# A change to a kernel

A Trainium2 kernel in raw Bass. Each change is traced through the code before it is run; then its result is given, and at the end why.

## The inputs

From the reference program:

~~~python
D_MODEL = 1024
BATCH = 1
SEQ = 512
DEPTH = 2
GRID_W = 64
CTX_LEN = 256
NORM_EPS = 1e-6
HEAD_DIM = D_MODEL // 16
GLA_HEADS = 4
GLA_DV = HEAD_DIM
GLA_DK = HEAD_DIM // 2
GLA_GATE_RANK = 16
GLA_TAU = 16.0
GLA_CHUNK = 64
NAT_HEADS = 4
NAT_DH = HEAD_DIM
NAT_WIN_R = 8
NAT_WIN_C = 16
DIFF_HEADS = 4
DIFF_DH = HEAD_DIM
Q_BLOCK = 128
ROPE_BASE = 10000.0
PEER_HEADS = 8
PEER_NKEYS = 128
PEER_EXPERTS = PEER_NKEYS * PEER_NKEYS
PEER_QDIM = 128
PEER_HALF = PEER_QDIM // 2
PEER_TOPK = 16
PEER_TOKEN_BLOCK = 128
GLA_WIDTH = GLA_HEADS * GLA_DV
NAT_WIDTH = NAT_HEADS * NAT_DH
DIFF_WIDTH = DIFF_HEADS * 2 * DIFF_DH
MIX_WIDTH = GLA_WIDTH + NAT_WIDTH + DIFF_WIDTH
PROJ_SIZES = (GLA_HEADS * GLA_DK, GLA_HEADS * GLA_DK, GLA_WIDTH, GLA_WIDTH, GLA_GATE_RANK, GLA_GATE_RANK,
              NAT_WIDTH, NAT_WIDTH, NAT_WIDTH, DIFF_WIDTH, DIFF_WIDTH, DIFF_WIDTH)
PROJ_WIDTH = sum(PROJ_SIZES)
kernel_name = "hybrid_gla_natten_diffattn_peer_dit"
def setup_inputs(seed: int = 0) -> dict:
    key = jax.random.key(seed)
    ks = jax.random.split(key, 21)
    D = D_MODEL
    def nrm(k, shape, s):
        return jax.random.normal(k, shape, jnp.float32) * s
    return {
        "x": nrm(ks[0], (BATCH, SEQ, D), 1.0),
        "c": nrm(ks[1], (BATCH, D), 1.0),
        "ctx": nrm(ks[2], (BATCH, CTX_LEN, D), 1.0),
        "c_ctx": nrm(ks[3], (D,), 1.0),
        "ada_w": nrm(ks[4], (DEPTH, D, 6 * D), 0.5 * D ** -0.5),
        "ada_b": nrm(ks[5], (DEPTH, 6 * D), 0.01),
        "norm1_g": 1.0 + nrm(ks[6], (DEPTH, D), 0.02),
        "norm2_g": 1.0 + nrm(ks[7], (DEPTH, D), 0.02),
        "w_in": nrm(ks[8], (DEPTH, D, PROJ_WIDTH), D ** -0.5),
        "gla_gate_up": nrm(ks[9], (DEPTH, 2, GLA_GATE_RANK, GLA_HEADS * GLA_DK), GLA_GATE_RANK ** -0.5),
        "gla_gate_b": 1.0 + nrm(ks[10], (DEPTH, 2, GLA_HEADS * GLA_DK), 0.1),
        "gla_norm_g": 1.0 + nrm(ks[11], (DEPTH, GLA_WIDTH), 0.02),
        "nat_rpb": nrm(ks[12], (DEPTH, NAT_HEADS, 2 * NAT_WIN_R - 1, 2 * NAT_WIN_C - 1), 0.1),
        "diff_lambda": nrm(ks[13], (DEPTH, 4, DIFF_DH), 0.1),
        "diff_norm_g": 1.0 + nrm(ks[14], (DEPTH, DIFF_WIDTH), 0.02),
        "w_out": nrm(ks[15], (DEPTH, MIX_WIDTH, D), MIX_WIDTH ** -0.5),
        "peer_wq": nrm(ks[16], (DEPTH, D, PEER_HEADS * PEER_QDIM), D ** -0.5),
        "peer_subkeys": nrm(ks[17], (DEPTH, 2, PEER_NKEYS, PEER_HALF), PEER_HALF ** -0.5),
        "peer_u": nrm(ks[18], (DEPTH, PEER_EXPERTS, D), D ** -0.5),
        "peer_v": nrm(ks[19], (DEPTH, PEER_EXPERTS, D), PEER_HEADS ** -0.5),
        "final_g": 1.0 + nrm(ks[20], (D,), 0.02),
    }
def setup_inputs(seed=0):
    import zlib
    import numpy as np
    out = dict(_drawn_inputs(seed))
    spreads = {}
    factors = {'ada_b': 3.184,
     'norm1_g': 5.821,
     'norm2_g': 15.387,
     'gla_gate_b': 5.074,
     'gla_norm_g': 8.0,
     'nat_rpb': 8.0,
     'diff_lambda': 5.866,
     'diff_norm_g': 37.867,
     'final_g': 8.747}
    for name, (base, spread) in spreads.items():
        noise = np.random.default_rng([zlib.crc32(name.encode()), seed]).standard_normal(out[name].shape)
        drawn = base * np.exp(spread * noise) if base else spread * noise
        out[name] = jnp.asarray(drawn.astype(out[name].dtype))
    for name, factor in factors.items():
        out[name] = (out[name] * factor).astype(out[name].dtype)
    return out
~~~

## The kernel

This version passes the check below. Parts that the changes do not touch are left out, as marked.

~~~python
from contextlib import ExitStack
from math import exp as _exp
import numpy as np
import concourse.bass as bass
from concourse import mybir
ALU = mybir.AluOpType
ACT = mybir.ActivationFunctionType
F32 = mybir.dt.float32
U8 = mybir.dt.uint8
U32 = mybir.dt.uint32
AX_X = mybir.AxisListType.X
P = 128
D = 1024
KD = D // P
DEPTH = 2
SEQ, CTX = 512, 256
CT, LT = CTX // P, SEQ // P
NT = CT + LT
# ... lines 19 to 21 left out
GQ, GK, GV, GR, GG = 0, 128, 256, 512, 768
# ... lines 23 to 34 left out
ADA_PART = 2048
# ... lines 36 to 67 left out
    def sem(self, name):
        s = self.stack.enter_context(self.nc.semaphore(f"{self.name}_{name}"))
        self.sems.append(s)
        return s
    def sb(self, name, shape, dt=F32):
        return self.stack.enter_context(self.nc.sbuf_tensor(f"{self.name}_{name}", shape, dt))
# ... lines 74 to 93 left out
        self.eng, self.sem, self.count = eng, sem, 0
# ... lines 95 to 104 left out
def row_bcast(ap, n=P):
    return bass.AP(ap.tensor, ap.offset, [[0, n]] + [list(x) for x in ap.ap][-1:])
class Model:
    pass
def ada_strips(nc, m, acc, w, k):
    for strip in range(4):
        mm = nc.tensor.matmul(acc[32 * strip:32 * strip + 2], m.silu[:, :, k], w[:, 512 * strip:512 * strip + 512],
                              start=k == 0, stop=k == KD - 1)
    return mm
def ada_bias(eng, m, rows, part, sem):
    for strip in range(4):
        b = m.ada_b[0:1, ADA_PART * part + 512 * strip:ADA_PART * part + 512 * strip + 512]
        eng.dma_start(rows[32 * strip:32 * strip + 2], bass.AP(b.tensor, b.offset, [[0, 2], [1, 512]])).then_inc(sem, 16)
def ada_store(eng, m, rows, part, sem):
    for strip in range(4):
        at = ADA_PART * part + 512 * strip
        eng.dma_start(m.mods[0][:, at:at + 512], rows[32 * strip:32 * strip + 2]).then_inc(sem, 16)
def setup(nc, m):
    with Stage(nc, "setup") as st:
        w = st.sb("ada", [P, KD, ADA_PART])
        cond = st.sb("cond", [2 * KD, P])
        silu_rows = st.sb("silurows", [2 * KD, P])
        rows = st.sb("rows", [P, 512])
# ... lines 128 to 131 left out
        ada = [st.sem(f"ada{i}") for i in range(KD)]
        silu_ready, used, added, squared = st.sem("silu"), st.sem("used"), st.sem("added"), st.sem("squared")
        stored, padded, silu_tr, silu_col = (st.sem(x) for x in ("stored", "padded", "silutr", "silucol"))
        x_in, ctx_in = st.sem("xin"), st.sem("ctxin")
        with nc.Block() as block:
            @block.sync
            def _(sp):
# ... lines 139 to 142 left out
                for k in range(KD):
                    sp.dma_start(w[:, k], m.ada_w[0, k * P:(k + 1) * P, 0:ADA_PART]).then_inc(ada[k], 16)
                sp.wait_ge(added, 4)
                ada_store(sp, m, rows, 0, stored)
                sp.wait_ge(stored, 64)
            @block.scalar
            def _(act):
                ada_bias(act, m, rows, 0, biases)
# ... lines 151 to 168 left out
            def _(pe):
# ... lines 170 to 173 left out
                for k in range(KD):
                    pe.wait_ge(ada[k], 16)
                    ada_strips(nc, m, acc, w[:, k], k).then_inc(used, 1)
            @block.vector
            def _(dve):
                nc.vector.memset(m.pad[:], 0.0).then_inc(padded, 1)
                dve.wait_ge(silu_tr, 1)
                nc.vector.tensor_copy(m.silu[:].rearrange("p s k -> p (s k)"), tr[:, 0:2 * KD]).then_inc(silu_col, 1)
                dve.wait_ge(biases, 64)
                dve.wait_ge(used, KD)
                for strip in range(4):
                    row = rows[32 * strip:32 * strip + 2]
                    nc.vector.tensor_tensor(row, row, acc[32 * strip:32 * strip + 2], ALU.add).then_inc(added, 1)
def mod_row(m, l, ctx, which):
    return m.mods[l].rearrange("s (w d) -> s w d", w=6)[ctx, which]
def norm_modulate(nc, m, l, gain, which, t0, HT, st, block, ht, rows_of, H=None, after=None, squares=True):
# ... lines 190 to 194 left out
    rows, ssq, mean, root, inv = (st.sem(x) for x in ("mod_rows", "ssq", "mean", "root", "inv"))
    coef, hs, hb, trs, shifts = (st.sem(x) for x in ("coef", "hscaled", "h", "htr", "shifts"))
    ev0, ev1 = ht
    tiles = list(range(t0, NT))
# ... lines 199 to 201 left out
    def _(sp):
        sp.dma_start(g, row_bcast(gain)).then_inc(rows, 16)
        for s in streams:
            sp.dma_start(sc[:, s], row_bcast(mod_row(m, l, 1 - s, which + 1))).then_inc(rows, 16)
# ... lines 206 to 220 left out
    def _(dve):
        def coefficients():
            dve.wait_ge(rows, 16 * (1 + len(streams)))
            for s in streams:
                nc.vector.scalar_tensor_tensor(out=sc[:, s], in0=sc[:, s], scalar=1.0, in1=g,
                                               op0=ALU.add, op1=ALU.mult).then_inc(coef, 1)
# ... lines 227 to 229 left out
        nc.vector.tensor_scalar(stat[:, 1, t0:NT], m.ssq[:, t0:NT], 1.0 / D, EPS, ALU.mult, ALU.add).then_inc(mean, 1)
# ... lines 231 to 250 left out
    def _(pool):
        pool.wait_ge(shifts, 16 * len(streams))
        for i, t in enumerate(tiles):
            pool.wait_ge(hs, i + 1)
            b = i % 2 if own else t
            nc.gpsimd.tensor_tensor(h[:, b], h[:, b], sh[:, 0 if t < CT else 1], ALU.add).then_inc(hb, 1)
    @block.tensor
    def _(pe):
        for i, t in enumerate(tiles):
# ... lines 260 to 263 left out
            for k in range(KD):
                mm = nc.tensor.transpose(tr[:, i % 2, k // 4, (k % 4) * P:(k % 4 + 1) * P],
                                         h[:, i % 2 if own else t, k * P:(k + 1) * P], m.ident)
            mm.then_inc(trs, 1)
            if after is not None:
                after(pe, i)
def project(nc, m, l, HT, PR, scratch):
    last = l == DEPTH - 1
    first = l == 0
    WR, BANKS, AR = 2, 3, 2
    EARLY = min(NT - 1, BANKS)
    ADA_FROM, ADA_STEP, PARTS = NT + 2, 2, (1, 2)
    with Stage(nc, f"proj{l}") as st:
# ... lines 277 to 281 left out
        if first:
            ada, rows = st.sb("ada", [P, AR, ADA_PART]), st.sb("rows", [P, len(PARTS), 512])
            mod = st.ps("mod", [P, 512])
            adas = [st.sem(f"ada{i}") for i in range(AR)]
            biases, used, added, stored = (st.sem(x) for x in ("biases", "used", "added", "stored"))
        work = [(c, t) for c, (_, _, need) in enumerate(PROJ_CHUNKS) for t in range(NT) if need or not last or t >= CT]
        with nc.Block() as block:
            def product(pe, i):
# ... lines 290 to 298 left out
                for k in range(KD):
                    mm = nc.tensor.matmul(acc[:, i % BANKS, 0:wd], HT[:, k, t * P:(t + 1) * P], w[:, c % WR, k, 0:wd],
                                          start=k == 0, stop=k == KD - 1)
                mm.then_inc(prods, 1)
            def early(pe, i):
                if 0 < i <= EARLY:
# ... lines 305 to 317 left out
            def _(pe):
                for i in range(EARLY, len(work)):
                    product(pe, i)
                    n = ada_step(i)
                    if n < ADA_N:
                        pe.wait_ge(adas[n % AR], 16 * (n // AR + 1))
                        if n and n % KD == 0:
                            pe.wait_ge(added, 4 * (n // KD))
                        ada_strips(nc, m, mod, ada[:, n % AR], n % KD).then_inc(used, 1)
            @block.scalar
            def _(act):
                if not first:
                    return
                for p, part in enumerate(PARTS):
                    ada_bias(act, m, rows[:, p], part, biases)
                for n in range(ADA_N):
# ... lines 334 to 336 left out
                    act.dma_start(ada[:, n % AR], m.ada_w[0, k * P:(k + 1) * P, at:at + ADA_PART]).then_inc(adas[n % AR], 16)
                for p, part in enumerate(PARTS):
                    act.wait_ge(added, 4 * (p + 1))
                    ada_store(act, m, rows[:, p], part, stored)
                act.wait_ge(stored, 64 * len(PARTS))
            @block.vector
            def _(dve):
                for i, (c, t) in enumerate(work):
# ... lines 345 to 348 left out
                    if n < ADA_N and n % KD == KD - 1:
# ... lines 350 to 353 left out
                        for strip in range(4):
                            row = rows[32 * strip:32 * strip + 2, p]
                            nc.vector.tensor_tensor(row, row, mod[32 * strip:32 * strip + 2], ALU.add).then_inc(added, 1)
# ... lines 357 to 360 left out
def build(nc, a, out, stop=None, keep=None):
# ... lines 362 to 367 left out
    m.mods = nc.dram_tensor("mods", (DEPTH, 2, 6 * D), F32, kind="Internal").ap()
    m.rpb_pad = nc.dram_tensor("rpb_pad", (DEPTH * HEADS * 15, GRID_W, P), F32, kind="Internal").ap()
    with ExitStack() as ctx:
        def sb(name, shape, dt=F32):
            return ctx.enter_context(nc.sbuf_tensor(name, shape, dt))
        m.X = sb("X", [P, NT, D])
        m.silu = sb("silu", [P, 2, KD])
# ... lines 375 to 391 left out
def layer(nc, m, l, stop):
    t0 = CT if l == DEPTH - 1 else 0
    with nc.sbuf_tensor(f"Y{l}", [P, NT, D], F32) as Y:
        with nc.sbuf_tensor(f"PR{l}", [P, NT, PROJ], F32) as PR:
            with nc.sbuf_tensor(f"HT{l}", [P, KD, TOK], F32) as HT:
# ... lines 397 to 409 left out
def bcast(ap, at, n):
    dims = [list(x) for x in ap.ap]
    return bass.AP(ap.tensor, ap.offset, dims[:at] + [[0, n]] + dims[at:])
def stretch(ap, n):
    dims = [list(x) for x in ap.ap]
    assert dims[-1][1] == 1
    return bass.AP(ap.tensor, ap.offset, dims[:-1] + [[0, n]])
def gla(nc, m, l, PR, Y):
# ... lines 418 to 420 left out
    with ExitStack() as ctx:
        def sb(name, shape):
            return ctx.enter_context(nc.sbuf_tensor(f"gla{l}_{name}", shape, F32))
        QT, KT = sb("QT", [P, TOK]), sb("KT", [P, TOK])
        B = sb("B", [P, 2, NT, P + 1])
        QW = sb("QW", [P, 2, TOK])
        S = sb("S", [P, 2, NT, 256])
        gla_gates(nc, m, l, PR, QT, KT, B, QW, S, orders)
        gla_scores(nc, m, l, t0, PR, Y, QT, KT, B, QW, S, orders)
def gla_gates(nc, m, l, PR, QT, KT, B, QW, S, orders):
    with Stage(nc, f"gates{l}") as st:
# ... lines 432 to 446 left out
        with nc.Block() as block:
# ... lines 448 to 452 left out
            def _(pe):
                pe.wait_ge(small, 32)
                nc.tensor.transpose(acc[:, 0, 0:2], brow[:], m.small[0:2, 0:2]).then_inc(btr, 1)
                for t in range(NT):
# ... lines 457 to 462 left out
                    for d in range(2):
                        mm = nc.tensor.transpose(tr[0:16, t % 2, (2 + d) * P:(3 + d) * P],
                                                 PR[:, t, GG + 16 * d:GG + 16 * d + 16], m.ident)
                    mm.then_inc(trs, 1)
# ... lines 467 to 513 left out
            def _(dve):
# ... lines 515 to 526 left out
                for d in range(2):
                    dve.wait_ge(zs, d + 1)
                    nc.vector.tensor_scalar(g[:, d], Z[:, d, 0:TOK], bcol[:, d:d + 1], None, ALU.add).then_inc(zbs, 1)
                for d in range(2):
# ... lines 531 to 533 left out
                    for t in range(NT):
                        ins = nc.vector.tensor_tensor_scan(B[:, d, t, 1:P + 1], ones[:], g[:, d, t * P:(t + 1) * P], 0.0,
                                                           ALU.mult, ALU.add)
# ... lines 537 to 548 left out
                for i, (d, n) in enumerate(steps):
# ... lines 550 to 553 left out
                    link(nc.vector.scalar_tensor_tensor(out=S[:, d, n + 1], in0=S[:, d, n], scalar=tot[:, d, t:t + 1],
                                                        in1=U[:, d], op0=ALU.mult, op1=ALU.add))
def level_half(ap, s, half):
    return ap.rearrange("p (n a s) -> p n a s", a=2, s=s)[:, :, half]
def gla_scores(nc, m, l, t0, PR, Y, QT, KT, B, QW, S, orders):
    tiles = [(d, t) for d in range(2) for t in range(t0, NT)]
    n_dir = NT - t0
    BANKS = 6
    OPERANDS_AT = 1
    with Stage(nc, f"glascore{l}") as st:
# ... lines 564 to 567 left out
        A = st.sb("A", [P, 2, HEADS, P])
        levels = A[:].rearrange("p b h i -> p (b h) i")
        sc = st.ps("sc", [P, BANKS, 512])
        O = st.ps("O", [P, 2, 512])
# ... lines 572 to 575 left out
        with nc.Block() as block:
# ... lines 577 to 583 left out
            def _(act):
# ... lines 585 to 590 left out
                def expand(n):
# ... lines 592 to 596 left out
                    for h, rows in enumerate(head_rows):
                        nc.scalar.activation(Q[rows, n % 2, NLEV - 1, h], QT[rows, t * P:(t + 1) * P], ACT.Copy)
                    act.wait_ge(qf, n + 1)
                    for h, rows in enumerate(head_rows):
                        ins = nc.scalar.activation(Q[rows, n % 2, 0:NLEV - 1, h], QF[rows], ACT.Copy)
# ... lines 602 to 625 left out
            def _(pe):
                def output(n):
# ... lines 628 to 631 left out
                    nc.tensor.matmul(O[:, n % 2, 0:256], QW[:, d, t * P:(t + 1) * P], S[:, d, orders[d].index(t)],
                                     start=True, stop=False, skip_group_check=True)
                    for h in range(HEADS):
                        mm = nc.tensor.matmul(O[:, n % 2, 64 * h:64 * h + 64], A[:, n % 2, h], PR[:, t, GV + 64 * h:GV + 64 * h + 64],
                                              start=False, stop=h == HEADS - 1, skip_group_check=True)
                    mm.then_inc(outs, 1)
# ... lines 638 to 654 left out
            def _(dve):
# ... lines 656 to 672 left out
                def evacuate(n):
                    d, t = tiles[n]
                    if d == 1:
# ... lines 676 to 678 left out
                        nc.vector.tensor_tensor(Y[:, t, 0:256], Y[:, t, 0:256], O[:, n % 2, 0:256], ALU.add).then_inc(ev1, 1)
# ... lines 680 to 716 left out
def attention(nc, m, l, PR, Y, kind):
# ... lines 718 to 729 left out
    first_wide = wide.index(1)
    with Stage(nc, f"{kind}{l}") as st:
        QT, KT = st.sb("QT", [P, CQ, 2, TOK]), st.sb("KT", [P, CQ, TOK])
        E = st.sb("E", [P, 2, maps, TOK])
        AT = st.sb("AT", [P, 2, TOK])
        stat = st.sb("stat", [P, 3, 16])
        S = st.ps("S", [P, 2, 1024])
        tr = st.ps("tr", [P, 2, 512])
        O = st.ps("O", [P, 2, 512])
# ... lines 739 to 759 left out
        with nc.Block() as block:
            @block.sync
            def _(sp):
# ... lines 763 to 769 left out
                row = m.rpb_pad[0:1]
                for half in range(2):
                    for h in range(HEADS):
                        src = bass.AP(row.tensor, (l * HEADS + h) * 15 * GRID_W * P + GRID_W - 1, [[P - 1, GRID_W], [GRID_W * P, 15], [1, GRID_W]])
                        sp.dma_start(bias[GRID_W * half:GRID_W * half + GRID_W, h, half:half + 15], src).then_inc(biases, 16)
            @block.gpsimd
            def _(pool):
# ... lines 777 to 781 left out
                for h in range(HEADS):
                    nc.gpsimd.tensor_tensor(b[:, h], b[:, h], bcast(m.window, 1, 14), ALU.add).then_inc(biased, 1)
                pool.wait_ge(rotary, 16)
                for t in range(CT, NT):
                    cos = bcast(rope[:, t - CT, 0:64], 1, 8)
                    sin = rope[:, t - CT, 64:128].rearrange("p (a h f) -> p a h f", a=2, h=2)
                    for c0 in (DQ, DK):
# ... lines 789 to 796 left out
                        link(nc.gpsimd.tensor_tensor(x, r1[:], r2[:], ALU.add))
            @block.tensor
            def _(pe):
                for t in range(NT):
# ... lines 801 to 803 left out
                    for c in range(CQ):
                        mm = nc.tensor.transpose(S[:, t % 2, 512 + c * P:512 + (c + 1) * P], PR[:, t, k0 + c * P:k0 + (c + 1) * P], m.ident)
                    for c in range(CQ if t >= tq else 0):
                        mm = nc.tensor.transpose(S[:, t % 2, c * P:(c + 1) * P], PR[:, t, q0 + c * P:q0 + (c + 1) * P], m.ident)
                    mm.then_inc(prep, 1)
# ... lines 809 to 811 left out
                def score(u):
                    t, h = units[u]
                    for j in range(maps):
# ... lines 815 to 819 left out
                        for a, b in ((0, 512), (512, TOK)) if wide[u] else ((0, CTX),):
                            mm = nc.tensor.matmul(S[:, g % 2, a:b], q, KT[:, c, a:b], start=True, stop=True)
                        mm.then_inc(scores, 1)
                def output(u):
# ... lines 824 to 830 left out
                    for c in range(nk):
                        mm = nc.tensor.matmul(O[:, u % 2, 0:dv], AT[:, u % 2, c * P:(c + 1) * P],
                                              PR[:, c, v0 + h * dv:v0 + (h + 1) * dv], start=c == 0, stop=c == nk - 1)
                    mm.then_inc(outs, 1)
                score(0)
                for u, (t, h) in enumerate(units):
# ... lines 837 to 843 left out
                    for c in range(keys[u] // P):
                        mm = nc.tensor.transpose(tr[:, c // 4, (c % 4) * P:(c % 4 + 1) * P], E[:, u % 2, 0, c * P:(c + 1) * P], m.ident)
                    mm.then_inc(trs, 1)
# ... lines 847 to 850 left out
            def _(act):
                for t in range(NT):
                    act.wait_ge(prep, t + 1)
                    if t < tq:
                        act.nop().then_inc(evq, 1)
                        continue
                    for half in range(2):
                        rows = slice(64 * half, 64 * half + 64)
                        ins = nc.scalar.activation(QT[rows, :, half, t * P:(t + 1) * P],
                                                   S[rows, t % 2, 0:CQ * P].rearrange("p (c n) -> p c n", n=P),
# ... lines 861 to 911 left out
            def _(dve):
# ... lines 913 to 919 left out
                if diff:
                    dve.wait_ge(loads, 16)
                    nc.vector.tensor_tensor_reduce(out=sq[:, 0:64], in0=lam[:, 0], in1=lam[:, 1], scale=1.0, scalar=0.0,
                                                   op0=ALU.mult, op1=ALU.add, accum_out=lamv[:, 0:1])
                    nc.vector.tensor_tensor_reduce(out=sq[:, 64:128], in0=lam[:, 2], in1=lam[:, 3], scale=1.0, scalar=0.0,
                                                   op0=ALU.mult, op1=ALU.add, accum_out=lamv[:, 1:2]).then_inc(lams, 1)
# ... lines 926 to 928 left out
                def maxima(u):
                    t, h = units[u]
                    s, r, nk = u % 2, u % 3, keys[u]
                    for j in range(maps):
                        g = maps * u + j
                        dve.wait_ge(scores, g + 1)
                        if diff or not wide[u]:
                            nc.vector.tensor_reduce(stat[:, r, j:j + 1], S[:, g % 2, 0:nk], AX_X, ALU.max, negate=True).then_inc(negs, 1)
                            continue
# ... lines 938 to 941 left out
                        link(nc.vector.tensor_tensor_reduce(
                            out=SB[:, s], in0=S[:, g % 2, CTX:TOK], in1=bias[:, h, first:first + 8].rearrange("p r c -> p (r c)"),
                            scale=1.0, scalar=stat[:, r, 2:3], op0=ALU.add, op1=ALU.max, accum_out=stat[:, r, 3:4]))
                        nc.vector.tensor_scalar(stat[:, r, 0:1], stat[:, r, 3:4], -1.0, None, ALU.mult).then_inc(negs, 1)
                def combine(u):
# ... lines 947 to 950 left out
                    if diff:
# ... lines 952 to 954 left out
                        nc.vector.scalar_tensor_tensor(out=E[:, s, 0, 0:nk], in0=E[:, s, 1, 0:nk], scalar=stat[:, r, 10:11],
                                                       in1=E[:, s, 0, 0:nk], op0=ALU.mult, op1=ALU.add).then_inc(probs, 1)
                    elif wide[u]:
                        link(nc.vector.tensor_tensor(stat[:, r, 6:7], stat[:, r, 4:5], stat[:, r, 5:6], ALU.add))
# ... lines 959 to 967 left out
                def gla_output(step):
# ... lines 969 to 971 left out
                    elif step == 1:
                        done(nc.vector.tensor_reduce(g_stat[:, 0, 0:n], g_sq[:, tq:NT].rearrange("p t (h v) -> p (t h) v", v=64),
                                                     AX_X, ALU.add))
                    elif step == 2:
                        nc.vector.tensor_scalar(g_stat[:, 1, 0:n], g_stat[:, 0, 0:n], 1.0 / 64, EPS, ALU.mult, ALU.add).then_inc(g_mean, 1)
                    elif step == 3:
                        dve.wait_ge(g_gains, 16)
                        done(nc.vector.tensor_tensor(o, o, bcast(g_gain[:], 1, n_out), ALU.mult))
                    elif step == 4:
                        dve.wait_ge(g_silus, 1)
                        done(nc.vector.tensor_tensor(o, o, g_silu[:, tq:NT], ALU.mult))
                    elif step == 5:
# ... lines 984 to 1010 left out
def finish(nc, m, out):
    with Stage(nc, "finish") as st:
        g, junk, stat, y = st.sb("g", [P, D]), st.sb("junk", [P, D]), st.sb("stat", [P, 4, LT]), st.sb("y", [P, LT, D])
        rows, ssq, mean, root, inv, ys, stored = (st.sem(x) for x in ("rows", "ssq", "mean", "root", "inv", "y", "stored"))
        with nc.Block() as block:
            @block.sync
            def _(sp):
                sp.dma_start(g[:], row_bcast(m.a["final_g"])).then_inc(rows, 16)
                for t in range(LT):
                    sp.wait_ge(ys, t + 1)
                    sp.dma_start(out[0, t * P:(t + 1) * P], y[:, t]).then_inc(stored, 16)
                sp.wait_ge(stored, 16 * LT)
# ... lines 1023 to 1031 left out
            def _(dve):
                dve.wait_ge(ssq, LT)
                nc.vector.tensor_scalar(stat[:, 1], stat[:, 0], 1.0 / D, EPS, ALU.mult, ALU.add).then_inc(mean, 1)
# ... lines 1035 to 1037 left out
                dve.wait_ge(rows, 16)
# ... lines 1039 to 1043 left out
def key_scores(nc, pe, s, sems, ps, step, queries):
    if step:
        pe.wait_ge(sems.searched, 2 * step)
    for n in range(2 * step, 2 * step + 2):
        h = n % PH
        for half in range(2):
            rows = slice(64 * half, 64 * half + 64)
            mm = nc.tensor.matmul(key_place(ps, n, half), queries[rows, h],
                                  s.sub[rows], start=True, stop=True)
    mm.then_inc(sems.keyed, 1)
def search(nc, dve, link, s, sems, ps, n):
# ... lines 1055 to 1077 left out
    at = link.mark(nc.vector.tensor_tensor(cand, stretch(val[:, 0].rearrange("p (i o) -> p i o", o=1), TOPK),
                                           bcast(val[:, 1], 1, TOPK), ALU.add))
# ... lines 1080 to 1095 left out
def select(nc, dve, link, s, sems, l, j, place):
# ... lines 1097 to 1108 left out
    for half in range(2):
        for a in range(0, PH, HH):
# ... lines 1111 to 1120 left out
            at = link.mark(nc.vector.tensor_reduce(s.sel[:, half, heads], s.hot[:], AX_X, ALU.add))
            yield
    link.hold(at)
    at = link.mark(nc.vector.scalar_tensor_tensor(out=s.sel[:, 2], in0=s.sel[:, 0], scalar=float(NKEYS), in1=s.sel[:, 1],
                                                  op0=ALU.mult, op1=ALU.add))
    yield
    link.hold(at)
    at = link.mark(nc.vector.tensor_scalar(s.chosen[:, place], s.sel[:, 2], float(l * EXPERTS), None, ALU.add))
    dve.wait_ge(sems.soft, j + 1)
    soft = s.soft[:].rearrange("p (h k) -> p h k", k=TOPK)
    also = link.mark(nc.vector.tensor_reduce(s.sums[:, 0], soft, AX_X, ALU.add))
# ... lines 1132 to 1144 left out
def softmax_exp(nc, act, s, sems, j):
    act.wait_ge(sems.shifted, j + 1)
    nc.scalar.activation(s.soft[:], s.soft[:], ACT.Exp).then_inc(sems.soft, 1)
def search_sems(st):
    sems = Model()
    sems.queries, sems.keyed, sems.searched, sems.shifted, sems.soft, sems.chosen, sems.gated, sems.chain = (
        st.sem(x) for x in ("queries", "keyed", "searched", "shifted", "soft", "chosen", "gated", "chain"))
    return sems
def experts(nc, m, l, t0, Y):
    tiles = list(range(t0, NT))
    T = len(tiles)
    n_heads = T * HEADS
    rstat = m.rstat
    GROUPS, GROUP = 32, 4
    RGROUPS = RING // GROUP
    u_rows, v_rows = (m.a[n].rearrange("l e d -> (l e) d") for n in ("peer_u", "peer_v"))
# ... lines 1161 to 1167 stand in the diff
    LAG = 16
    OUT_AT, TURNED_AT = LAG + 12, 48
    U_ALL, V_ALL = T * SLOTS, T * SLOTS
    FIRST_V = SLOTS + LAG
    TAIL = U_ALL - FIRST_V
    streams = [0, 1] if t0 < CT else [0]
    norm_streams = [0, 1] if t0 < CT else [1]
    with Stage(nc, f"experts{l}") as st:
        s = Model()
        s.U, s.V = st.sb("U", [P, RING, D]), st.sb("V", [P, RING, D])
        w_out, wq = s.U, s.V
        s.H = Y
        s.QT = st.sb("QT", [P, NT, PH, P])
        rows = s.QT[:, t0 + 1:NT].rearrange("p t h n -> p t (h n)")
        n_s = len(norm_streams)
        g, sc, sh = rows[:, 0], rows[:, 1:1 + n_s], rows[:, 1 + n_s:1 + 2 * n_s]
        lent = st.sb("lent", [P, KD * TOK])
        HT = lent[:].rearrange("p (k n) -> p k n", n=TOK)
        s.spread, s.part_out = lent[:, 0:P * 32], lent[:, P * 32:P * 32 + D]
        s.G = st.sb("G", [P, 2, D])
# ... lines 1188 to 1195 stand in the diff
        s.top, s.pos = st.sb("top", [P, PH, TOPK]), st.sb("pos", [P, PH, TOPK], U32)
        s.rest, s.cand = st.sb("rest", [P, 2, NKEYS]), st.sb("cand", [P, 256])
        sub_rows = s.cand[:, 0:NKEYS].rearrange("n (s d) -> n s d", s=2)
        s.idxf, s.part, s.partf = st.sb("idxf", [P, 2, PH, TOPK]), st.sb("part", [P, 2, SLOTS], U32), st.sb("partf", [P, 2, SLOTS])
        s.hot, s.sel = st.sb("hot", [P, SLOTS // 2, TOPK]), st.sb("sel", [P, 3, SLOTS])
        s.soft, s.sums = st.sb("soft", [P, SLOTS]), st.sb("sums", [P, 2, PH])
        s.chosen, s.expert, s.gate = st.sb("chosen", [P, 2, SLOTS]), st.sb("expert", [P, 2, SLOTS], U32), st.sb("gate", [P, 2, SLOTS])
        s.turned = st.sb("turned", [P, 2, P], U32)
        s.dots, s.gelu, s.w = st.sb("dots", [P, 2, SLOTS]), st.sb("gelu", [P, SLOTS]), st.sb("w", [P, SLOTS])
        s.iota = m.iota
        acc = st.ps("acc", [P, 2, 2, 512])
        ps = st.ps("keys", [P, 2, 512])
        tr = st.ps("tr", [P, 512])
        mod = st.ps("mod", [P, 512])
        out_acc, turn = acc[:, 0], acc[:, 1]
        sems = search_sems(st)
        ug, vg = m.ug, m.vg
        st.gathers = ug + vg
        gains, w_in, gate_in, key_in, wq_in, coef_in, shift_in = (st.sem(x) for x in (
            "gains", "wout", "gatein", "keyin", "wq", "coefin", "shiftin"))
        w_in2, wq_in2 = st.sem("wout2"), st.sem("wq2")
        means, roots, normed, coefs, ytrs, turns, ev0, ev1, prods, scaled1, added1 = (st.sem(x) for x in (
            "means", "roots", "normed", "coefs", "subtr", "turns", "ev0", "ev1", "prods", "resid", "xadded"))
        squared, mean, root, hs, qprods, qev, subbed = (st.sem(x) for x in (
            "squared", "mean", "root", "h", "qprods", "qev", "subbed"))
# ... lines 1221 to 1227 stand in the diff
        order += [("h", T - 1)]
        place = {what: n for n, what in enumerate(order)}
        between = {0: [], 1: [("y", 2)], 2: [("h", 1), ("y", 3)]}
        for i in range(3, T):
            between[i] = [("h", i - 1)] + ([("y", i + 1)] if i + 1 < T else [])
        def turned_into(kind, i):
            return turn_out[:, i % 2] if kind == "y" else HT[:, :, tiles[i] * P:(tiles[i] + 1) * P]
        def query_banks(i):
            return [tr[:], mod[:]] if i == 0 else [acc[:, 0, 0], acc[:, 0, 1]]
        def token(k):
            return 32 * (k % GROUP) + k // GROUP
        def v_slot(v):
            if v < TAIL:
                return s.V[:, v % RING], vg[v % RING], 16 * (v // RING + 1)
            q = v - TAIL
            if q % (2 * RING) < RING:
                return s.V[:, q % RING], vg[q % RING], 16 * (TAIL // RING + q // (2 * RING) + 1)
            return s.U[:, q % RING], ug[q % RING], 16 * (U_ALL // RING + q // (2 * RING) + 1)
        with nc.Block() as block:
            @block.gpsimd
            def _(pool):
                pool.wait_ge(prods, 2 * T)
                for n in range(FIRST_V + V_ALL):
                    j, k = n // SLOTS, n % SLOTS
                    if n < U_ALL:
                        if k == 0:
                            pool.wait_ge(sems.chosen, j + 1)
                        if n >= RING:
                            pool.wait_ge(dots, n - RING + 1)
                        pool.indirect_dma_start(s.U[:, n % RING], None, u_rows, bass.IndirectOffsetOnAxis(
                            ap=s.expert[:, j % 2, k:k + 1], axis=0)).then_inc(ug[n % RING], 16)
                    v = n - FIRST_V
                    if v >= 0:
# ... lines 1261 to 1266 stand in the diff
                            elif v >= TAIL + 2 * RING:
                                pool.wait_ge(sums, v // GROUP - 2 * RGROUPS + 1)
                            elif v >= RING:
                                pool.wait_ge(sums, v // GROUP - RGROUPS + 1)
                        into, done, _ = v_slot(v)
                        pool.indirect_dma_start(into, None, v_rows, bass.IndirectOffsetOnAxis(
                            ap=s.turned[:, i % 2, e:e + 1], axis=0)).then_inc(done, 16)
                for v in range(V_ALL - 2 * RING, V_ALL):
                    _, done, count = v_slot(v)
                    pool.wait_ge(done, count)
            @block.sync
            def _(sp):
                sp.dma_start(gain[:], row_bcast(m.a["diff_norm_g"][l])).then_inc(gains, 16)
                sp.dma_start(sub_rows, m.a["peer_subkeys"][l].rearrange("s n d -> n s d")).then_inc(key_in, 16)
                for half, sem in ((0, w_in), (1, w_in2)):
                    cols = slice(512 * half, 512 * half + 512)
                    sp.dma_start(w_out[:, :, cols], m.a["w_out"][l].rearrange("(k p) n -> p k n", p=P)[:, :, cols]).then_inc(sem, 16)
                for x in range(2):
                    sp.dma_start(gate_row[:, x], row_bcast(mod_row(m, l, 1 - x, 2))).then_inc(gate_in, 16)
                sp.dma_start(g, row_bcast(m.a["norm2_g"][l])).then_inc(coef_in, 16)
                for x, stream in enumerate(norm_streams):
                    sp.dma_start(sc[:, x], row_bcast(mod_row(m, l, 1 - stream, 4))).then_inc(coef_in, 16)
                for x, stream in enumerate(norm_streams):
                    sp.dma_start(sh[:, x], row_bcast(mod_row(m, l, 1 - stream, 3))).then_inc(shift_in, 16)
                for half, sem in ((0, wq_in), (1, wq_in2)):
                    cols = slice(512 * half, 512 * half + 512)
                    sp.dma_start(wq[:, :, cols], m.a["peer_wq"][l].rearrange("(k p) n -> p k n", p=P)[:, :, cols]).then_inc(sem, 16)
                sp.wait_ge(scaled1, 2 * T)
                for stream in streams:
                    sp.dma_start(s.G[:, stream], row_bcast(mod_row(m, l, stream, 5))).then_inc(gates, 16)
# ... lines 1297 to 1314 stand in the diff
            def _(act):
                def evacuate(kind, i):
                    act.wait_ge(turns, place[kind, i] + 1)
                    nc.scalar.activation(turned_into(kind, i)[:, 0:4], turn[:, 0].rearrange("p (k n) -> p k n", n=P),
                                         ACT.Copy).then_inc(ev0, 1)
                def square(i):
                    act.wait_ge(added1, 2 * i + 2)
                    nc.scalar.activation(Y[:, tiles[i]], m.X[:, tiles[i]], ACT.Square, accum_out=stat[:, 0, i:i + 1]).then_inc(squared, 1)
                def square_root(i):
                    act.wait_ge(mean, i + 1)
                    nc.scalar.activation(stat[:, 2, i:i + 1], stat[:, 1, i:i + 1], ACT.Sqrt).then_inc(root, 1)
                def queries(i):
                    for b, bank in enumerate(query_banks(i)):
                        act.wait_ge(qprods, 2 * i + b + 1)
                        nc.scalar.activation(s.QT[:, tiles[i], 4 * b:4 * b + 4], bank.rearrange("p (h n) -> p h n", n=P),
                                             ACT.Copy).then_inc(qev, 1)
# ... lines 1331 to 1338 left out
                for i in range(1, T):
# ... lines 1340 to 1343 left out
                evacuate("h", T - 1)
                softmax_exp(nc, act, s, sems, 0)
                act.wait_ge(hs, T)
                for i in range(1, T):
# ... lines 1348 to 1350 left out
                for j in range(T + 1):
                    if j:
# ... lines 1353 to 1359 left out
                        for c in range(GROUP):
                            into = bass.AP(s.spread.tensor, s.spread.offset + c * 32 * 32, [[KD * TOK, P], [33, 32]])
                            ins = nc.scalar.activation(into, tr[:, P + 32 * c:P + 32 * c + 32], ACT.Copy)
                        ins.then_inc(spread, 1)
                    if j + 1 < T:
                        softmax_exp(nc, act, s, sems, j + 1)
            @block.tensor
            def _(pe):
                def transposes(kind, i):
# ... lines 1369 to 1374 left out
                    for k in range(KD):
                        if kind == "y" and k == KD // 2:
                            pe.wait_ge(normed, i + 1)
                        mm = nc.tensor.transpose(turn[:, k // 4, (k % 4) * P:(k % 4 + 1) * P],
                                                 Y[:, tiles[i], k * P:(k + 1) * P], m.ident)
                    mm.then_inc(turns, 1)
                def project_out(i, half):
# ... lines 1382 to 1388 left out
                    for k in range(KD):
                        mm = nc.tensor.matmul(out_acc[:, half], turn_out[:, i % 2, k], w_out[:, k, half * 512:(half + 1) * 512],
                                              start=k == 0, stop=k == KD - 1)
                    mm.then_inc(prods, 1)
                def queries(i):
# ... lines 1394 to 1396 left out
                    if i == 1:
                        pe.wait_ge(scaled1, 2 * T)
                    for b, bank in enumerate(query_banks(i)):
# ... lines 1400 to 1403 left out
                        for c in range(4):
                            h = 4 * b + c
                            for k in range(KD):
                                mm = nc.tensor.matmul(bank[:, c * P:(c + 1) * P], wq[:, k, h * P:(h + 1) * P],
                                                      HT[:, k, tiles[i] * P:(tiles[i] + 1) * P], start=k == 0, stop=k == KD - 1)
                        mm.then_inc(qprods, 1)
# ... lines 1410 to 1430 left out
                transposes("y", 3)
                scores(0, 2)
                project_out(3, 0)
                project_out(3, 1)
                scores(0, 3)
                transposes("h", 2)
                for i in range(4, T):
                    transposes("y", i)
                    project_out(i, 0)
                    project_out(i, 1)
                    transposes("h", i - 1)
                transposes("h", T - 1)
                queries(1)
                for G in range((FIRST_V + V_ALL) // GROUP):
                    j, g = G // GROUPS, G % GROUPS
                    if j + 1 < T and g in STEP_AT:
# ... lines 1447 to 1459 stand in the diff
                        pe.wait_ge(weights, j)
                        pe.wait_ge(turned, j)
                        if j > 1:
                            pe.wait_ge(spread, j - 1)
                        nc.tensor.transpose(tr[:, P:2 * P], s.w[:], m.ident).then_inc(wtr, 1)
                    if j < T and g == EXPERTS_AT:
                        pe.wait_ge(sems.chosen, j + 1)
                        if j:
                            pe.wait_ge(spread, j)
                        nc.tensor.transpose(tr[:, 0:P], s.chosen[:, j % 2], m.ident).then_inc(etr, 1)
                    V = G - FIRST_V // GROUP
                    if V >= 0:
                        i, g = V // GROUPS, V % GROUPS
                        if g == 0:
                            pe.wait_ge(spread, i + 1)
                            if i >= 2:
                                pe.wait_ge(scaled, i - 1)
                        for c in range(GROUP):
                            _, done, count = v_slot(V * GROUP + c)
                            pe.wait_ge(done, count)
                        for half in range(2):
                            for c in range(GROUP):
                                e = 32 * c + g
                                mm = nc.tensor.matmul(acc[32 * c:32 * c + 32, i % 2, half], s.spread[:, e * 32:e * 32 + 32],
                                                      v_slot(V * GROUP + c)[0][:, 512 * half:512 * half + 512],
                                                      start=g == 0, stop=g == GROUPS - 1)
                        mm.then_inc(sums, 1)
            @block.vector
            def _(dve):
# ... lines 1489 to 1499 left out
                def residual(i):
                    t = tiles[i]
                    for half in range(2):
                        dve.wait_ge(prods, 2 * i + half + 1)
                        nc.vector.tensor_tensor(half_out[:, half], out_acc[:, half],
# ... lines 1505 to 1507 left out
                        nc.vector.tensor_tensor(x, x, half_out[:, half], ALU.add).then_inc(added1, 1)
                def normalise(i):
                    t = tiles[i]
                    x = norm_streams.index(0 if t < CT else 1)
                    dve.wait_ge(squared, i + 1)
                    nc.vector.tensor_scalar(stat[:, 1, i:i + 1], stat[:, 0, i:i + 1], 1.0 / D, EPS, ALU.mult, ALU.add).then_inc(mean, 1)
# ... lines 1514 to 1518 left out
                    nc.vector.tensor_tensor(Y[:, t], Y[:, t], sh[:, x], ALU.add).then_inc(hs, 1)
# ... lines 1520 to 1530 left out
                nc.vector.tensor_scalar(rstat[:, 1, 0:n_heads], rstat[:, 0, 0:n_heads], 1.0 / 128, EPS, ALU.mult, ALU.add).then_inc(means, 1)
# ... lines 1532 to 1544 left out
                for x in range(n_s):
                    link(nc.vector.scalar_tensor_tensor(out=sc[:, x], in0=sc[:, x], scalar=1.0, in1=g, op0=ALU.add, op1=ALU.mult))
# ... lines 1547 to 1550 left out
                for i in range(4, T):
# ... lines 1552 to 1557 left out
                for i in range(4, T):
                    tile(i, 14)
                evacuate("h", T - 1)
                for _ in finding:
                    pass
                def add_out(j):
# ... lines 1564 to 1567 left out
                    nc.vector.tensor_tensor(s.part_out, acc[:, j % 2].rearrange("p a b -> p (a b)"), s.G[:, stream],
# ... lines 1569 to 1571 left out
                    link(nc.vector.tensor_tensor(m.X[:, tiles[j]], m.X[:, tiles[j]], s.part_out, ALU.add))
# ... lines 1573 to 1577 left out
                    nc.vector.tensor_tensor(s.w[:], s.gate[:, j % 2], s.gelu[:], ALU.mult).then_inc(weights, 1)
                for j in range(T):
                    finding = retrieve(nc, dve, link, s, sems, ps, l, j + 1, (j + 1) % 2) if j + 1 < T else iter(())
                    adding = add_out(j - 2) if j >= 2 else iter(())
                    for k in range(SLOTS):
                        n = j * SLOTS + k
                        dve.wait_ge(ug[n % RING], 16 * (n // RING + 1))
                        nc.vector.tensor_tensor_reduce(out=s.U[:, n % RING], in0=s.U[:, n % RING], in1=s.H[:, tiles[j]],
                                                       scale=1.0, scalar=0.0, op0=ALU.mult, op1=ALU.add,
                                                       accum_out=s.dots[:, j % 2, k:k + 1]).then_inc(dots, 1)
                        if j and k == WEIGHTS_AT:
                            weigh(j - 1)
                        if k in (OUT_AT, OUT_AT + 2):
                            next(adding, None)
                        elif k == TURNED_AT:
                            dve.wait_ge(etr, j + 1)
# ... lines 1594 to 1604 stand in the diff
                        pass
def kernel(**inputs):
    import numpy as _np
    import concourse.bacc as _bacc
    from concourse import mybir as _mybir
    from concourse.bass_utils import run_bass_kernel_spmd as _run
    nc = _bacc.Bacc("TRN2", target_bir_lowering=False, num_devices=1)
    arrays, args = {}, {}
    for name, a in list(inputs.items()) + list(shape_constants().items()):
        a = _np.ascontiguousarray(a)
        arrays[f"in_{name}_dram"] = a
        args[name] = nc.dram_tensor(f"in_{name}_dram", a.shape, _mybir.dt.from_np(a.dtype), kind="ExternalInput").ap()
    out = nc.dram_tensor("out_dram", (1, SEQ, D), F32, kind="ExternalOutput").ap()
    build(nc, args, out)
    r = _run(nc, [arrays], core_ids=[0])
    return r.results[0]["out_dram"]
~~~

## The check

Each version is built for the chip and then run in the instruction-level simulator with its race detector on. The run must end, and the outputs must be finite and agree with the reference within bounds. A version can fail by a data race, a semaphore race, a deadlock, NaN or inf, wrong values, a read of memory that it has not written, or a refusal by the build. The simulator fills memory that was never written with NaN and refuses most reads of bytes that still belong to an earlier tile.

## Change 1, to the kernel above

~~~diff
--- before.py
+++ after.py
@@ -1161,7 +1161,11 @@
     more = l + 1 < DEPTH
     CW = 256
     CHUNKS = 6 * D // CW
-    MOD_AT, MOD_ADD = [4, 10, 16, 22], [56, 104]
+    EARLY_AT = [3, 6, 8, 11, 14]
+    LATE_AT = list(range(15, 32)) + [32, 32]
+    MOD_AT = EARLY_AT + LATE_AT
+    MOD_ADD = [36, 52, 62, 68, 76, 84, 92, 100, 108, 116, 124, 134]
+    EARLY, AHEAD, BIASES = len(EARLY_AT), 5, 8
     STEP_AT, SIDE_AT = [0, 4, 8, 12], 8
     QUERIES_AT = [1, 5, 9, 13]
     EXPERTS_AT, WEIGHTS_AT, WTR_AT = 9, 2, 1
@@ -1188,8 +1192,18 @@
         gate_row = s.G
         turn_out = st.sb("YT", [P, 2, KD, P])
         s.ada = turn_out[:].rearrange("p a k n -> p (a k n)").rearrange("p (k c) -> p k c", c=CW)
-        s.rows = st.sb("adarows", [2, 2 * CW])
         half_out = st.sb("half", [P, 2, 512])
+        ada_bufs = [s.V[:, 2 * b:2 * b + 2].rearrange("p a n -> p (a n)").rearrange("p (k c) -> p k c", c=CW) for b in range(4)] + [s.ada]
+        def ada_of(i):
+            if i < EARLY:
+                return AHEAD - 1, i + 1
+            n = i - EARLY
+            return n % AHEAD, n // AHEAD + 1 + (EARLY if n % AHEAD == AHEAD - 1 else 0)
+        def ada_place(i):
+            return ada_bufs[ada_of(i)[0]]
+        def bias_rows(p):
+            q = 32 * (p % 4)
+            return half_out[q:q + 2, p // 4 % 2]
         gain, s.sub = st.sb("gain", [P, 512]), st.sb("sub", [P, NKEYS])
         stat = st.sb("stat", [P, 3, NT])
         s.val, s.idx = st.sb("val", [P, 2, PH, TOPK]), st.sb("idx", [P, 2, PH, TOPK], U32)
@@ -1221,7 +1235,8 @@
         dots, gelus, weights, sums, scaled, zeroed, gates = (st.sem(x) for x in (
             "dots", "gelus", "weights", "vsums", "scaled", "zeroed", "gates"))
         etr, wtr, turned, spread = (st.sem(x) for x in ("etr", "wtr", "turned", "spread"))
-        adas, rows_in, modded, added, stored = (st.sem(x) for x in ("adas", "rowsin", "modded", "added", "stored"))
+        rows_in, modded, added, stored = (st.sem(x) for x in ("rowsin", "modded", "added", "stored"))
+        ada_in = [st.sem(f"adain{i}") for i in range(AHEAD)]
         order = [("y", 0), ("y", 1), ("h", 0), ("y", 2), ("h", 1), ("y", 3), ("h", 2)]
         for i in range(4, T):
             order += [("y", i), ("h", i - 1)]
@@ -1261,6 +1276,8 @@
                         i, e = v // SLOTS, token(v % SLOTS)
                         if v % SLOTS == 0:
                             pool.wait_ge(turned, i + 1)
+                        if more and v == 0:
+                            pool.wait_ge(modded, CHUNKS)
                         if v % GROUP == 0:
                             if TAIL + RING <= v < TAIL + 2 * RING:
                                 pool.wait_ge(dots, U_ALL - RING + v % RING + GROUP)
@@ -1297,18 +1314,32 @@
                 if more:
                     sp.wait_ge(prods, 2 * T)
                     w, b = m.ada_w[l + 1].rearrange("(k p) n -> p k n", p=P), m.ada_b[l + 1:l + 2]
+                    def load_bias(p):
+                        row = b[:, 2 * p * CW:2 * (p + 1) * CW]
+                        sp.dma_start(bias_rows(p), bass.AP(row.tensor, row.offset, [[0, 2], [1, 2 * CW]])).then_inc(rows_in, 16)
+                    def store_rows(p):
+                        sp.wait_ge(added, p + 1)
+                        sp.dma_start(m.mods[l + 1][:, 2 * p * CW:2 * (p + 1) * CW], bias_rows(p)).then_inc(stored, 16)
+                    sp.wait_ge(added1, 2 * T)
                     for i in range(CHUNKS):
-                        if i:
+                        if 0 < i < EARLY:
                             sp.wait_ge(modded, i)
-                        sp.dma_start(s.ada, w[:, :, i * CW:(i + 1) * CW]).then_inc(adas, 16)
-                        if i % 2 == 0:
-                            if i:
-                                sp.wait_ge(stored, 16 * (i // 2))
-                            for row in range(2):
-                                sp.dma_start(s.rows[row:row + 1], b[:, i * CW:(i + 2) * CW]).then_inc(rows_in, 16)
-                        else:
-                            sp.wait_ge(added, i // 2 + 1)
-                            sp.dma_start(m.mods[l + 1][:, (i - 1) * CW:(i + 1) * CW], s.rows[:]).then_inc(stored, 16)
+                        elif i == EARLY:
+                            sp.wait_ge(qprods, 2 * T)
+                        elif i >= EARLY + AHEAD - 1:
+                            sp.wait_ge(modded, i - AHEAD + 1)
+                        sp.dma_start(ada_place(i), w[:, :, i * CW:(i + 1) * CW]).then_inc(ada_in[ada_of(i)[0]], 16)
+                        if i == 0:
+                            for p in range(BIASES):
+                                load_bias(p)
+                        if i % 2 and i >= EARLY + 2:
+                            store_rows((i - EARLY - 2) // 2)
+                            if i == 13:
+                                sp.wait_ge(stored, 64)
+                                for p in range(BIASES, CHUNKS // 2):
+                                    load_bias(p)
+                    for p in range((CHUNKS - EARLY - 1) // 2, CHUNKS // 2):
+                        store_rows(p)
                     sp.wait_ge(stored, 16 * (CHUNKS // 2))
                 sp.wait_ge(gates, 16 * len(streams))
             @block.scalar
@@ -1447,13 +1478,16 @@
                         scores(j + 1, STEP_AT.index(g))
                     if j == 0 and g in QUERIES_AT and QUERIES_AT.index(g) + 2 < T:
                         queries(QUERIES_AT.index(g) + 2)
-                    if more and j < CHUNKS // 4 and g in MOD_AT:
-                        i = 4 * j + MOD_AT.index(g)
-                        pe.wait_ge(adas, 16 * (i + 1))
-                        if i >= 2 and i % 2 == 0:
-                            pe.wait_ge(added, i // 2)
+                    for i in range(CHUNKS if more else 0):
+                        if MOD_AT[i] != G:
+                            continue
+                        pair = i // 2
+                        pe.wait_ge(ada_in[ada_of(i)[0]], 16 * ada_of(i)[1])
+                        if i % 2 == 0 and pair >= 4:
+                            pe.wait_ge(added, pair - 3)
+                        q = 32 * (pair % 4)
                         for k in range(KD):
-                            mm = nc.tensor.matmul(mod[0:2, i % 2 * CW:i % 2 * CW + CW], m.silu[:, :, k], s.ada[:, k],
+                            mm = nc.tensor.matmul(mod[q:q + 2, i % 2 * CW:i % 2 * CW + CW], m.silu[:, :, k], ada_place(i)[:, k],
                                                   start=k == 0, stop=k == KD - 1)
                         mm.then_inc(modded, 1)
                     if 0 < j <= T and g == WTR_AT:
@@ -1594,11 +1628,12 @@
                             nc.vector.tensor_copy(s.turned[:, j % 2], tr[:, 0:P]).then_inc(turned, 1)
                         elif k >= SIDE_AT:
                             next(finding, None)
-                        if more and k in MOD_ADD:
-                            i = 2 * j + MOD_ADD.index(k)
-                            dve.wait_ge(modded, 2 * (i + 1))
-                            dve.wait_ge(rows_in, 32 * (i + 1))
-                            nc.vector.tensor_tensor(s.rows[:], s.rows[:], mod[0:2], ALU.add).then_inc(added, 1)
+                        if more and n in MOD_ADD:
+                            p = MOD_ADD.index(n)
+                            dve.wait_ge(modded, 2 * (p + 1))
+                            dve.wait_ge(rows_in, 16 * (BIASES if p < BIASES else CHUNKS // 2))
+                            q = 32 * (p % 4)
+                            nc.vector.tensor_tensor(bias_rows(p), bias_rows(p), mod[q:q + 2], ALU.add).then_inc(added, 1)
                 weigh(T - 1)
                 for j in (T - 2, T - 1):
                     for _ in add_out(j):
~~~

### Trace

1. Hunks in order.
 - Constants: `MOD_AT` becomes 24 absolute G values (3, 6, 8, 11, 14, 15..31, 32, 32). `MOD_ADD` becomes 12 absolute n values.
 - Buffers: `s.rows` goes. `ada_bufs` is four views of `s.V` plus `s.ada` (the YT bytes). Bias rows live in `half_out`.
 - Semaphores: `adas` becomes five `ada_in`.
 - Pool: one wait on `modded` at v == 0.
 - Sync: a new load, bias and store schedule.
 - PE: outputs go to `mod[q:q+2]`, q = 32*(pair%4), with a new `added` wait.
 - Vector: adds at n in `MOD_ADD`, on `bias_rows(p)` and `mod[q:q+2]`.

2. Sizes. `w_out = s.U` receives KD blocks, so RING is 8. `s.V[:, 2*b:2*b+2]` holds 2048 contiguous floats, which is 8 by 256, and four views cover slots 0..7. For l = 0, T = 6, SLOTS = 128, FIRST_V = 144 and CHUNKS = 24. `MOD_AT` has 5+17+2 = 24 entries and `MOD_ADD` has 12. SBUF shrinks by `s.rows`, and the semaphores grow by four. For l = 1 `more` is false, so PE loops over range(0).

3. Do the weight loads overwrite live data?
 - Chunks 0..4 go to buffer 4, the YT bytes. `sp.wait_ge(prods, 2 * T)` means the last `project_out` has read `turn_out`.
 - Loads 1..4 wait `modded` ≥ i, so the previous chunk has been consumed.
 - Chunk 5 enters `s.V[0:2]`, which is `wq`. `sp.wait_ge(qprods, 2 * T)` covers all six `queries`, the last at G = 13. Chunks 6..8 follow in queue order.
 - Chunk 9 goes to buffer 4 with `modded` ≥ 5, after chunk 4.
 - Chunk 10 goes to buffer 0 with `modded` ≥ 6, after chunk 5.
 - Chunk 23 has n = 18 and goes to buffer 3, last held by chunk 18; `modded` ≥ 19 covers it.
 Every reuse is ordered.

4. Semaphore counts. Buffer 4 takes chunks 0..4 (counts 1..5), then 9, 14 and 19. For 9 the formula gives 4//5+1+5 = 6, for 14 it gives 7, for 19 it gives 8. Buffer 0 takes 5, 10, 15 and 20 as 1..4. Two loads into one buffer are never in flight together, because the second waits for the matmuls that followed the first's full count. The DMA rule about shared semaphores is therefore respected.

5. Can a V gather land on ada data still being read? Pool reaches v = 0 at n = 144 and meets `pool.wait_ge(modded, CHUNKS)`. All 24 products, hence all ada loads, are complete. Later gathers are issued after it on the same queue. This holds.

6. Bias rows in `half_out`. The residual's last reader is the add that increments `added1`, and `sp.wait_ge(added1, 2 * T)` precedes the first bias load. p = 0..3 use half 0 and p = 4..7 use half 1, in quadrants 0, 32, 64 and 96. p = 8..11 reuse half 0. At i = 13 the stores issued are p = 0 (i=7), 1 (i=9), 2 (i=11) and 3 (i=13), so `stored` ≥ 64 is the full sum of exactly four. `rows_in` ≥ 128 is the full sum of the first eight, since the other four are issued only after `added` ≥ 4. For p ≥ 8 the wait is 192, the full twelve. The broadcast source `[[0, 2], [1, 2 * CW]]` fills both rows, and only a source repeats.

7. Stores. Odd i from 7 to 23 store p = 0..8. The tail is range(9, 12), so all twelve are stored. Each waits `added` ≥ p+1, and the end waits 192.

8. PSUM `mod`. Pair 0 writes quadrant 0, pair 4 writes it again. `pe.wait_ge(added, pair - 3)` gives 1 for pair 4 and 8 for pair 11, so the vector read of the former pair is done. PE may now write quadrant 32 while Vector reads quadrant 0 of the same bank. The Trainium skill's PSUM page says different quadrants of one bank may be accessed together, and that `first_mm` clears bits only in the quadrants written. The odd chunk's start clears bits but not the finished even half. Output at partition 96 with two rows matches `ada_strips`. The vector add takes one PSUM input and one SBUF input, which is legal. `queries(0)` also used this bank, and its evacuation must precede score products that read QT; those waits are left out and the first chunk's dependence on them is not new.

9. Does Sync deadlock against Vector? Store s is issued at i = 2s+7 and needs `modded` ≥ 2s+2, so only chunks up to 2s+1, already loaded. The bias reload needs `added` ≥ 4, met at n = 68 with `modded` ≥ 8. Pair 4 (G = 18) needs `added` 1. Pair 11 (G = 32) needs `added` 8, at n = 100. Vector n = 124 needs `modded` 22, from G = 31, and n = 134 needs 24. U gathers for n ≤ 144 are issued before the pool wait, so n = 134 is supplied. No cycle appears here.

10. Do the key scores close a cycle? `key_scores` waits `searched` ≥ 2*step. Taking tile 1's steps as 4..7, G = 4 needs 10, G = 8 needs 12 and G = 12 needs 14: two, four and six heads of tile 1. Vector advances `finding` once per k from 8, except at 28, 30 and 48.
 - n = 36 needs G = 6, so two heads in 27 advances.
 - n = 52 needs G = 11, so four heads in 42.
 - n = 62 needs G = 15, so six heads in 52.
 The old code proved four heads by n = 56 (46 advances) and six by n = 104 (94). The first demand follows from that with nearly equal heads. The third is tighter than proven.

11. How many yields has one head? The body of `search` is mostly left out, so it cannot be counted. Six heads in 52 allow between eight and nine yields per head, and `searched` may fire before a head's last yield because it need only release the key bank. A search that yields once per dependent stage (max, replace, max, index, the sum, then the same on candidates) would come near eight or nine. Nothing printed shows a count over that, so a deadlock is possible but not shown.

12. G = 32: `scores(2, 0)` comes before chunks 22 and 23 and needs `searched` 16, all of tile 1's heads. Those are issued during j = 0, before n = 134. `turned` ≥ 1 for the pool comes at n = 48, unaffected.

13. Weighing. Buffer reuse, counts, quadrants, stores and the gather handover all close. The riskiest new access is the ada load into `s.V` over `wq`, closed by `sp.wait_ge(qprods, 2 * T)`, with the gathers behind `pool.wait_ge(modded, CHUNKS)`. The residual doubt is the early add at n = 62 against the search pace, which would hang. The forecast is a pass.

Verdict before the run: it passes the check (chance of passing: 77 in 100).

### Result

The version passed the check. It also gave the right result on a Trainium2 chip.

## Why change 1 passed

A near version failed with a semaphore race:

~~~text
SemaphoreRace: DVE (I-14498) waits for semaphore $148 experts0_rowsin >= 16, which can be met by SP (I-10321) (incremented it to 16) and also by SP (I-10328) (incremented it to 128): on hardware the wait may pass after either.
~~~

From that version to this one (the hunks that bear on the fault; 4 others are left out):

~~~diff
--- before.py
+++ after.py
@@ -1329,7 +1335,8 @@
                         if i % 2 and i >= EARLY + 2:
                             store_rows((i - EARLY - 2) // 2)
-                        elif i % 2 == 0 and i // 2 >= BIASES:
-                            sp.wait_ge(stored, 16 * (i // 2 - BIASES + 1))
-                            load_bias(i // 2)
+                            if i == 13:
+                                sp.wait_ge(stored, 64)
+                                for p in range(BIASES, CHUNKS // 2):
+                                    load_bias(p)
                     for p in range((CHUNKS - EARLY - 1) // 2, CHUNKS // 2):
                         store_rows(p)
@@ -1625,5 +1632,5 @@
                             p = MOD_ADD.index(n)
                             dve.wait_ge(modded, 2 * (p + 1))
-                            dve.wait_ge(rows_in, 16 * (p + 1))
+                            dve.wait_ge(rows_in, 16 * (BIASES if p < BIASES else CHUNKS // 2))
                             q = 32 * (p % 4)
                             nc.vector.tensor_tensor(bias_rows(p), bias_rows(p), mod[q:q + 2], ALU.add).then_inc(added, 1)
~~~

The most fragile place is the shared semaphore `rows_in`. At `if i == 0`, Sync issues eight bias loads with no wait between them. The rule is on the Trainium skill's DMA page: DMAs in flight together may finish in any order, and their increments can fill a count meant for one of them. Among DMAs that may be in flight together on one semaphore, a wait on that semaphore proves that a given row landed only if it asks for their full sum.

The near version waited `16 * (p + 1)`. Its message names this: the wait for `experts0_rowsin` >= 16 can be met by the increment to 16 or by the one to 128, which is eight loads of 16.

This version waits `16 * (BIASES if p < BIASES else CHUNKS // 2)`, so 128 or 192. For the 128 to mean the first eight, the last four must be issued later. Each `store_rows` waits `added`, so `added` >= 4 precedes their issue, and the first add already needs 128. The reload of `half_out` waits `stored` >= 64, the full sum of the four stores issued by `i == 13`. The near version waited 16 on `stored` at `i // 2` = 8, when more than one store could be in flight; that is the same pattern, not run as a separate fault.

The trace in hindsight. Step 6 decided it: 128 is the full sum of eight loads, 192 of twelve, and `stored` >= 64 of exactly four stores. It treated these as sums that close, though step 13 ranked the load over `wq` as riskier and did not name the shared count. Recounted and correct: 27, 42 and 52 advances by n = 36, 52 and 62, and 46 and 94 for the old code. Steps 10 and 11 rested on the left-out body of `search` and an assumed step numbering; the pass settles their open hang doubt. Step 8 also left `queries(0)` evacuation to unseen waits, and the run raised nothing there.

To carry over. When a change puts several DMAs in flight on one semaphore, check that every wait asks for the full sum of the DMAs that may be in flight together, with all those before them, and that the increments of the next batch are ordered either after that wait or after the increments that it counts.
